# A change to a kernel

A Trainium2 kernel in raw Bass. Each change is traced through the code before it is run; then its result is given, and at the end why.

## The inputs

From the reference program:

~~~python
D_MODEL = 1024
BATCH = 1
SEQ = 256
DEPTH = 1
CHUNK = 64
D_MIX = D_MODEL
N_GROUPS = 4
GROUP_W = D_MIX // N_GROUPS
HEAD_DIM = 64
FOX_HEADS = GROUP_W // HEAD_DIM
FOX_DH = HEAD_DIM
Q_BLOCK = 128
FOX_BIAS_INIT = 2.0
GDN_HEADS = GROUP_W // HEAD_DIM
GDN_DK = HEAD_DIM
GDN_DV = HEAD_DIM
GDN_CONV = 4
HG_HEADS = GROUP_W // HEAD_DIM
HG_DK = HEAD_DIM
HG_DV = HEAD_DIM
HG_KW = HG_HEADS * HG_DK
GLA_HEADS = GROUP_W // HEAD_DIM
GLA_DV = HEAD_DIM
GLA_DK = HEAD_DIM // 2
GLA_KW = GLA_HEADS * GLA_DK
GLA_RANK = 16
GLA_NORM = 16.0
LA_BLOCK = 16
D_FF = ((8 * D_MODEL // 3 + 255) // 256) * 256
FFN_CONV = 3
EPS = 1e-6
IN_SIZES = (
    3 * GROUP_W, FOX_HEADS,
    3 * GROUP_W, GDN_HEADS, GDN_HEADS, GROUP_W,
    HG_KW, HG_KW, GROUP_W, GROUP_W,
    2 * GLA_KW, GROUP_W, GLA_RANK, GROUP_W,
)
IN_COLS = sum(IN_SIZES)
A_HEADS = 8
A_HEAD_DIM = 64
A_WIDTH = A_HEADS * A_HEAD_DIM
MOBA_BLOCK = 256
MOBA_TOPK = 3
MOBA_Q_CHUNK = 32
B_HEADS = 8
B_NOPE = 64
B_ROPE = 32
def setup_inputs(seed=0):
    out = dict(first_inputs(seed))
    for name, value in second_inputs(seed + 1).items():
        if name != "x":
            out[name + "_2"] = value
    return out
def setup_inputs(seed=0):
    import zlib
    import numpy as np
    out = dict(_drawn_inputs(seed))
    spreads = {}
    factors = {'fox_b_f': 19.006,
     'gla_b_gk': 4.737,
     'ffn_conv_b': 4.253,
     'mix_norm_g_2': 8.0,
     'q_norm_g_2': 8.0,
     'kv_norm_g_2': 8.0,
     'ffn_norm_g_2': 43.766,
     'final_norm_g_2': 7.497}
    for name, (base, spread) in spreads.items():
        noise = np.random.default_rng([zlib.crc32(name.encode()), seed]).standard_normal(out[name].shape)
        drawn = base * np.exp(spread * noise) if base else spread * noise
        out[name] = jnp.asarray(drawn.astype(out[name].dtype))
    for name, factor in factors.items():
        out[name] = (out[name] * factor).astype(out[name].dtype)
    return out
~~~

## The kernel

This version passes the check below. Parts that the changes do not touch are left out, as marked.

~~~python
import itertools
import math
import numpy as np
import concourse.bass as bass
from concourse import mybir
F32 = mybir.dt.float32
F16 = mybir.dt.float16
I32 = mybir.dt.int32
U32 = mybir.dt.uint32
ALU = mybir.AluOpType
ACT = mybir.ActivationFunctionType
AX = mybir.AxisListType
S = 256
D = 1024
EPS = 1e-6
# ... lines 16 to 23 left out
NG = 32
NT = S - NG
NK = 128 // NG
GROUPS = NT // 8
WHOLE = []
# ... lines 29 to 46 left out
W_UP = 64.0
LA_UP = 16.0
LA_LEAST = -60000.0
ACT_UP = 4.0
# ... lines 51 to 74 left out
def constant_block():
    p = np.arange(128)[:, None]
    f = np.arange(128)[None, :]
    parts = []
    def put(name, a):
        CONST_AT[name] = (sum(x.shape[1] for x in parts), a.shape[1])
        parts.append(np.ascontiguousarray(a, dtype=np.float32))
# ... lines 82 to 142 left out
class Banks:
# ... lines 144 to 149 left out
    def take(self, pe, *use, hold=False, counted=True, evictions=1):
        b = self.order.pop(0)
        if not hold:
            self.order.append(b)
        if self.uses[b]:
            pe.wait_ge(self.emptied[b], self.uses[b])
        self.uses[b] += evictions
        self.fills[b] += counted
        self.of[use] = (b, self.uses[b], self.fills[b])
        return self.tiles[b]
    def give(self, *use):
        self.order.append(self.of[use][0])
    def tile(self, *use):
        return self.tiles[self.of[use][0]]
    def fill(self, *use):
        return self.filled[self.of[use][0]]
    def empty(self, *use):
        return self.emptied[self.of[use][0]]
    def full(self, *use):
        b, _, n = self.of[use]
        return self.filled[b], n
# ... lines 171 to 178 left out
        self.t, self.at, self.end = tensor, at, end
    def take(self, *shape):
        n = int(np.prod(shape))
        assert self.at + n <= self.end, (self.at, n, self.end)
        ap = self.t[:, self.at:self.at + n]
        self.at += n
        if len(shape) == 2:
            return ap.rearrange("p (a b) -> p a b", a=shape[0])
        if len(shape) == 3:
            return ap.rearrange("p (a b c) -> p a b c", a=shape[0], b=shape[1])
        return ap
class Memory:
    pass
def memory(nc):
# ... lines 193 to 197 left out
    m.rows = sbuf("rows", NROWS)
    m.X = sbuf("X", 2 * D)[:, :].rearrange("p (t n) -> p t n", t=2)
    m.HT = sbuf("HT", 2 * D)[:, :].rearrange("p (c n) -> p c n", c=8)
# ... lines 201 to 209 left out
    def whole(at):
        return t[:, at:at + 2 * D].rearrange("p (t n) -> p t n", t=2)
# ... lines 212 to 214 left out
    m.ss = [tempo.take(4) for _ in range(4)]
    m.gdn_rstd = tempo.take(2, 8)
    m.beta, m.g, m.sp, m.xa = (tempo.take(2, 4) for _ in range(4))
    m.ea = tempo.take(4)
    m.Gc, m.Gl, m.ach = tempo.take(8), tempo.take(8), tempo.take(8)
    tempo.take(8)
    m.ek, m.eg, m.s_kb, m.s_kg, m.s_q, m.s_qi, m.s_ko = (tempo.take(2, 4) for _ in range(7))
    m.on_rstd = {n: tempo.take(2, 4) for n in ("gdn", "gla", "hg", "fox")}
    m.fox_rstd = tempo.take(2, 8)
    m.xf, m.lf = tempo.take(2, 4), tempo.take(2, 4)
    m.sums, m.mx, m.rec = {}, {}, {}
# ... lines 226 to 232 stand in the diff
    m.qkv = a.take(2, 768)
    mixers_at = a.at
    m.conv = a.take(6, 256)
    a = Arena(t, mixers_at, END)
    def narrow():
        return a.take(512)[:, 0:256].rearrange("p (h n) -> p h n", h=4)
    m.offs = [[narrow() for _ in range(2)] for _ in range(2)]
# ... lines 240 to 263 left out
    squared = a.at
# ... lines 265 to 281 left out
        at = lent.at
# ... lines 283 to 381 left out
    m.row_sums = m.h_rows
# ... lines 383 to 385 left out
    m.row_gate, m.row_dots, m.row_sel = (g.take(NG) for _ in range(3))
# ... lines 387 to 406 left out
    m.res, m.junk, m.X_back = whole(0), whole(2 * D), whole(4 * D)
    m.final_gain = t[:, 6 * D:7 * D]
    m.acc_kept = t[:, 8192:8192 + 8 * NT].rearrange("p (c n) -> p c n", c=8)
    return m
def K(m, name):
    a, n = CONST_AT[name]
    return m.cst[:, a:a + n]
# ... lines 414 to 420 left out
    at = FIRST_AT[name]
# ... lines 422 to 430 left out
def two(ap):
    return ap.rearrange("p (h n) -> p h n", h=2)
# ... lines 433 to 448 left out
class Loads:
    def __init__(self, d, ring, s):
        self.ring, self.s = ring, s
        self.src, self.at = [], {}
        def part(name, flat, sizes):
# ... lines 454 to 483 left out
        self.before = [max((j for j in range(i) if self.k[j] == k), default=None) for i, k in enumerate(self.k)]
# ... lines 485 to 544 left out
UN = 1.0 / (W_UP * X_UP)
UN_Y = 1.0 / (W_UP * ACT_UP)
SPLIT_OF = {"w_up": 0, "w_down": 22, "w_in2": 33, "w_a": 49, "w_b": 51, "w_out2": 53, "w_query": 57}
def tensor_program(k):
    pe, s, m, ps, ld = k.nc.tensor, k.s, k.m, k.ps, k.ld
    ident, ones = K(m, "ident"), K(m, "ones")
# ... lines 551 to 558 left out
    def norm_tile(n, t, idle=0):
        for q in range(2):
# ... lines 561 to 564 left out
            for i in range(4):
                c = 4 * q + i
                tr = pe.transpose(b[:, i * 128:(i + 1) * 128], m.xs[n][:, t, c * 128:(c + 1) * 128], ident)
            tr.then_inc(ps.fill("norm", n, t, q), 1)
# ... lines 569 to 638 left out
    def turn(use, srcs, rows=128, evictions=1):
        b = ps.take(pe, *use, evictions=evictions)
        for i, src in enumerate(srcs):
            tr = pe.transpose(b[0:rows, i * 128:(i + 1) * 128], src, ident)
# ... lines 643 to 648 left out
    def attention(p, n_heads, rows, vN, base, lag=1):
# ... lines 650 to 671 left out
        for step in range(n_heads + lag + 1):
# ... lines 673 to 732 left out
        for n, (src, at) in enumerate(((m.kn, 1), (m.kb, 1), (m.qn, 2), (m.qi, 2))):
# ... lines 734 to 836 left out
    def decayed(p, nb, vN, ahead=None):
# ... lines 838 to 849 left out
        def by_halves(use, K_, Q, tiles):
# ... lines 851 to 858 left out
            for r in range(2):
                done[r].then_inc(ps.fill(*use, r), 1)
# ... lines 861 to 893 left out
        mm.then_inc(ps.fill(p, "o"), 1)
# ... lines 895 to 911 left out
    def gla():
# ... lines 913 to 922 left out
        mm.then_inc(ps.fill("gla", "xg"), 1)
# ... lines 924 to 929 left out
    def fox():
# ... lines 931 to 939 left out
        for i0 in range(2):
# ... lines 941 to 947 left out
            mm.then_inc(ps.fill("fox_c", i0), 1)
# ... lines 949 to 966 left out
    def out_part(c0, t, g, parts=("hi", "lo")):
        b = ps.tile("out", g, t) if c0 or "hi" not in parts else ps.take(pe, "out", g, t, hold=True)
        pairs = (c0,) if c0 < 4 else (4, 6)
        for part in parts:
# ... lines 971 to 985 left out
        if c0 == 4 and "lo" in parts:
            mm.then_inc(ps.fill("out", g, t), 1)
            ps.give("out", g, t)
    for part in ("hi", "lo"):
# ... lines 990 to 993 left out
    for part in ("hi", "lo"):
# ... lines 995 to 1043 left out
    def latent():
# ... lines 1045 to 1052 left out
        for t in range(2):
            for i in range(2):
# ... lines 1055 to 1058 left out
                mm.then_inc(ps.fill("lat_q", t, i), 1)
        yield
        for t in range(2):
            for i in range(2):
                b = ps.take(pe, "lat_kv", t, i)
                pe.matmul(b[:, :], m.cT[:, 2, t * 128:(t + 1) * 128], m.wkv[:, 512 * i:512 * i + 512],
                          start=True, stop=True).then_inc(ps.fill("lat_kv", t, i), 1)
# ... lines 1066 to 1108 left out
    fill = filler()
# ... lines 1110 to 1133 left out
    for t in range(2):
        for q4 in range(4):
# ... lines 1136 to 1144 left out
            mm.then_inc(ps.fill("sub", t, q4), 1)
    def expert_in_whole(q):
# ... lines 1147 to 1150 left out
        for j in range(2):
            for c in range(8):
                mm = pe.matmul(b[:, j * 256:j * 256 + NT], w[:, j, c, :], HT[:, c, NG:256], start=(c == 0), stop=(c == 7))
                if 8 * j + c >= 4:
                    next(between, None)
        mm.then_inc(ps.fill("u", q), 1)
        for _ in between:
            pass
    def expert_in(q):
# ... lines 1160 to 1164 left out
        for j in range(2):
            for c in range(8):
                mm = three(b[:, j * 256:j * 256 + NT], (w_h[:, j, c, :], w_l[:, j, c, :]),
                           (m.xh[:, c, NG:256], m.xl[:, c, NG:256]), c == 0, c == 7, between if j else None)
        mm.then_inc(ps.fill("u", q), 1)
        for _ in between:
            pass
    def slots(t):
        b = ps.take(pe, "slots", t)
        pe.wait_ge(s["slots_named"], t + 1)
        pe.transpose(b[:, 0:128], m.selidx[t][:, 0, :], ident)
        pe.transpose(b[:, 128:256], m.selidx[t][:, 1, :], ident)
        pe.transpose(b[:, 256:384], m.slot_gate[t].rearrange("p h k -> p (h k)"),
                     ident).then_inc(ps.fill("slots", t), 1)
    def gates(g):
        oh, oh_lo = m.oh[g % 2], m.oh_lo[g % 2]
        for hf in range(2):
            b = ps.take(pe, "G", g, hf, evictions=2)
            pe.wait_ge(s["one_hots_act"], 2 * g + hf + 1)
            for i in range(4):
                for part in range(2):
                    mov = oh_lo[:, 2 * hf + i // 2, :, i % 2] if part else oh[:, 2 * hf + i // 2, 1, :, i % 2]
                    mm = pe.matmul(b[:, i * 128:(i + 1) * 128], oh[:, 2 * hf + i // 2, 0, :, i % 2], mov,
                                   start=(part == 0), stop=(part == 1))
                    if (i, part) == (3, 1):
                        mm.then_inc(ps.fill("G", g, hf), 1)
                    yield
    for q in range(64):
        if q in WHOLE:
            expert_in_whole(q)
        else:
# ... lines 1196 to 1202 stand in the diff
        for i in banks:
            for j in range(2):
                for odd in range(2):
                    c = 2 * i + odd
                    mm = three(acc[i][:, odd * 256:odd * 256 + NT], (w_h[:, j, c, :], w_l[:, j, c, :]),
                               (m.Wh[q % 3][:, j, 0:NT], m.Wl[q % 3][:, j, 0:NT]), (q, j, odd) == (0, 0, 0),
                               (q, j) == (63, 1), shared=True)
        return mm
    def expert_out_ready(q):
        pe.wait_ge(s["expert_lo"], len(SPLIT) + q + 1)
        pe.wait_ge(s["w_lo"], q + 1)
    def kept_turned(i):
# ... lines 1215 to 1244 stand in the diff
    ident = K(m, "ident")
    steps, variances = [0], [0]
    def step(ins):
        ins.then_inc(s["vector_step"], 1)
        steps[0] += 1
        return steps[0]
    def after(n):
        nv.wait_ge(s["vector_step"], n)
# ... lines 1253 to 1255 left out
    def variance(name, ap, scale):
        nv.tensor_scalar(ap, ap, scale, EPS, ALU.mult, ALU.add).then_inc(s["variance"], 1)
        variances[0] += 1
        k.power[name] = variances[0]
    def evict(use, dst, src, scale=None):
        nv.wait_ge(*ps.full(*use))
        if scale is None:
            nv.tensor_copy(dst, src).then_inc(ps.empty(*use), 1)
        else:
            nv.tensor_scalar(dst, src, scale, None, ALU.mult).then_inc(ps.empty(*use), 1)
    def norm_var(n, t):
        ss = m.ss[n][:, 2 * t:2 * t + 1]
        nv.wait_ge(s["norm_squared"], 2 * n + t + 1)
        c = step(nv.tensor_tensor(ss, ss, m.ss[n][:, 2 * t + 1:2 * t + 2], ALU.add))
        after(c)
        variance(("norm", n, t), ss, 1.0 / D)
    def norm_scaled(n, t):
        nv.wait_ge(s["rstd"], k.power["norm", n, t])
        if n == 0:
            nv.wait_ge(s[f"x{t}_landed"], 16)
        nv.tensor_scalar(m.xs[n][:, t, 512:1024], m.X[:, t, 512:1024], m.ss[n][:, 2 * t:2 * t + 1], None,
                         ALU.mult).then_inc(s["norm_half_b"], 1)
    def norm_turned(n, t):
# ... lines 1279 to 1283 left out
        ins.then_inc(ps.empty("norm", n, t, 1), 1)
    def h_lo(n, t):
        hi, lo = ((m.hh, m.hl), (m.hh2, m.hl2), (m.xh, m.xl))[n - 1]
        for q in range(2):
            at = (slice(None), slice(4 * q, 4 * q + 4), slice(t * 128, (t + 1) * 128))
# ... lines 1289 to 1296 left out
        nv.scalar_tensor_tensor(out=lo, in0=ld.slot(i), scalar=W_UP, in1=hi,
                                op0=ALU.mult, op1=ALU.subtract).then_inc(s["split_lo"], 1)
    def head_var(name, src, sq, ss, n_heads, width, mean=True):
# ... lines 1300 to 1304 left out
    def out_norm(p, gain, at, gated, parts=2):
# ... lines 1306 to 1313 left out
        nv.wait_ge(s["rstd"], k.power["out", p])
# ... lines 1315 to 1328 left out
        nv.scalar_tensor_tensor(out=dst, in0=x, scalar=-1.0, in1=x, op0=ALU.mult,
                                op1=ALU.min).then_inc(s["soft_in"], 1)
    def log_sigmoid(n, dst, x):
        nv.wait_ge(s["soft_ln"], n)
        return nv.scalar_tensor_tensor(out=dst, in0=x, scalar=0.0, in1=dst, op0=ALU.min, op1=ALU.subtract)
    def attention(p, n_heads, scale, base, lag=1, parts=1):
        sums, mx, rec, sc = m.sums[p], m.mx[p], m.rec[p], m.sc[p]
        sem = "moba" if p == "fox" else p
        def scores(h):
# ... lines 1338 to 1342 left out
            nv.scalar_tensor_tensor(out=sc[kk], in0=b[:, 0:384], scalar=scale, in1=K(m, "causal"),
                                    op0=ALU.mult, op1=ALU.add).then_inc(ps.empty(p, "scores", h), 1)
# ... lines 1345 to 1355 left out
        def weighted(h):
            if h % 4 == 3:
# ... lines 1358 to 1363 left out
                nv.tensor_tensor(
# ... lines 1365 to 1367 left out
                    .broadcast_to([128, 2, 4, 64]), ALU.mult).then_inc(ps.empty(*use), 1)
# ... lines 1369 to 1391 left out
        nv.scalar_tensor_tensor(out=lo, in0=ld.slot(j), scalar=W_UP, in1=hi,
                                op0=ALU.mult, op1=ALU.subtract).then_inc(s["first_lo"], 1)
# ... lines 1394 to 1407 left out
    def gdn_conv():
        for piece in range(3):
# ... lines 1410 to 1412 left out
            for kk in range(2):
                i, at = 2 * piece + kk, kk * 256
                for j in (1, 2, 3):
# ... lines 1416 to 1418 left out
                    if (kk, j) == (1, 3):
                        ins.then_inc(ps.empty("conv", piece), 1)
# ... lines 1421 to 1437 left out
        nv.scalar_tensor_tensor(out=lo, in0=w, scalar=W_UP, in1=hi, op0=ALU.mult,
                                op1=ALU.subtract).then_inc(s["out_lo"], 1)
    def mixed_lo(use, c0, n, tokens):
        at = (slice(None), slice(c0, c0 + n), tokens)
        nv.wait_ge(*ps.full(*use))
        nv.wait_ge(s["mixed_hi"], {0: 1, 2: 2}.get(c0) or 3 + tokens.start // 128)
        nv.scalar_tensor_tensor(out=m.MTl[at], in0=ps.tile(*use)[:, :].rearrange("p (c n) -> p c n", c=n),
                                scalar=ACT_UP, in1=m.MTh[at], op0=ALU.mult,
                                op1=ALU.subtract).then_inc(ps.empty(*use), 1)
# ... lines 1447 to 1457 left out
    def gdn():
        q, kk_, vv = m.qkv[:, :, 0:256], m.qkv[:, :, 256:512], m.qkv[:, :, 512:768]
        g, sp, xa, beta = m.g, m.sp, m.xa, m.beta
        def inverse_begun(t):
            nv.wait_ge(s[f"gdn_off{t}"], 1)
            nv.scalar_tensor_tensor(out=m.U[t], in0=m.offs[t][0], scalar=-1.0,
                                    in1=K(m, "ident_64").unsqueeze(1).broadcast_to([128, 4, 64]),
                                    op0=ALU.mult, op1=ALU.add).then_inc(s["gdn_U"], 1)
# ... lines 1466 to 1473 left out
        squared = step(nv.tensor_tensor(m.gdn_sq, m.qkv[:, :, 0:512], m.qkv[:, :, 0:512], ALU.mult))
# ... lines 1475 to 1478 left out
        nv.scalar_tensor_tensor(out=g, in0=sp, scalar=-1.0, in1=m.ea.unsqueeze(1).broadcast_to([128, 2, 4]),
                                op0=ALU.mult, op1=ALU.mult).then_inc(s["gdn_g"], 1)
# ... lines 1481 to 1497 left out
        ins.then_inc(ps.empty("gdn_G"), 1)
        nv.wait_ge(*ps.free("gdn_G"))
        nv.tensor_tensor(m.ek.rearrange("p t h -> p (t h)"), m.Gl, m.Gc, ALU.subtract).then_inc(s["gdn_ek"], 1)
        nv.wait_ge(s["rstd"], k.power["gdn"])
# ... lines 1502 to 1516 left out
        for t in range(2):
            nv.wait_ge(*ps.full("gdn_dec", t))
            nv.tensor_tensor(m.Yb[t].rearrange("p (r i) n -> p r i n", r=2),
                             heads_2x2(ps.tile("gdn_dec", t)[:, 0:256]), by_parity(m.Gc[:, 4 * t:4 * t + 4]),
                             ALU.subtract).then_inc(ps.empty("gdn_dec", t), 1)
# ... lines 1522 to 1525 left out
        for t in range(2):
            for par in range(2):
# ... lines 1528 to 1531 left out
                nv.tensor_tensor(m.AQ[t][:, par], ps.tile(*use)[:, 0:256].rearrange("p (n i w) -> p n i w", n=2, i=2),
                                 m.Yb[t][:, 2 * par:2 * par + 2, :].unsqueeze(1).broadcast_to([128, 2, 2, 64]),
                                 ALU.mult).then_inc(ps.empty(*use), 1)
# ... lines 1535 to 1539 left out
        for lev in range(1, 6):
            for t in range(2):
                yield
                if lev < 5:
# ... lines 1544 to 1546 left out
                    nv.tensor_tensor(T, T, change, ALU.subtract).then_inc(ps.empty(*use), 1)
# ... lines 1548 to 1550 left out
                nv.tensor_tensor(U, U, change, ALU.subtract).then_inc(ps.empty(*use), 1)
# ... lines 1552 to 1557 left out
        for j in range(4):
            t = j // 2
            now, nxt = St[j % 2], St[(j + 1) % 2]
            if j:
# ... lines 1562 to 1568 left out
                nv.tensor_tensor(vn[j % 2], m.u[t], ps.tile("gdn_v", j)[:, 0:256],
                                 ALU.subtract).then_inc(ps.empty("gdn_v", j), 1)
            yield
            if j < 3:
                b = ps.tile("gdn_state", j)
                mine = [(rows_of(r), slice(None), rows_of(r)) for r in range(2)]
                if j == 0:
# ... lines 1576 to 1579 left out
                    ins.then_inc(ps.empty("gdn_state", j), 1)
# ... lines 1581 to 1686 left out
        at = FIRST_AT["fox_q"]
# ... lines 1688 to 1718 left out
    def whole_T(name, dst, at=0, chunks=8):
# ... lines 1720 to 1726 left out
        nv.scalar_tensor_tensor(out=x_, in0=ps.tile(name, g, t)[:, :], scalar=UN_Y, in1=x_,
                                op0=ALU.mult, op1=ALU.add).then_inc(ps.empty(name, g, t), 1)
# ... lines 1729 to 1787 left out
        nv.scalar_tensor_tensor(out=m.al[:, i, :], in0=m.us[i % 4][:, 0, :], scalar=ACT_UP, in1=m.ah[:, i, :],
                                op0=ALU.mult, op1=ALU.subtract).then_inc(s["act_lo"], 1)
# ... lines 1790 to 1815 left out
        for hf in range(2):
# ... lines 1817 to 1836 left out
    def lo_T(use, hi, lo, c0, t):
        at = (slice(None), slice(c0, c0 + 4), slice(t * 128, (t + 1) * 128))
        nv.wait_ge(*ps.left(*use))
        nv.scalar_tensor_tensor(out=lo[at], in0=four(ps.tile(*use)[:, :]), scalar=ACT_UP, in1=hi[at], op0=ALU.mult,
                                op1=ALU.subtract).then_inc(ps.empty(*use), 1)
# ... lines 1842 to 1855 left out
    def rope(t, buf, n_heads, stride, at, half, f0):
        x = buf[:, t, :].rearrange("p (h w) -> p h w", w=stride)
        c_ = m.cos[:, t, f0:f0 + half].unsqueeze(1).broadcast_to([128, n_heads, half])
        s_ = m.sin[:, t, f0:f0 + half].unsqueeze(1).broadcast_to([128, n_heads, half])
# ... lines 1860 to 1868 left out
    def latent():
        yield
        for t in range(2):
# ... lines 1872 to 1876 left out
            ins.then_inc(ps.empty("lat_T", t), 1)
# ... lines 1878 to 1904 left out
    def gated(name, g, t):
# ... lines 1906 to 1909 left out
        nv.scalar_tensor_tensor(out=ap, in0=ps.tile(name, g, t)[:, :], scalar=UN_Y, in1=ap, op0=ALU.mult,
                                op1=ALU.mult).then_inc(ps.empty(name, g, t), 1)
        if off:
            nv.wait_ge(*ps.free(name, g, t))
            dst = m.gates[:, t, g * 512:(g + 1) * 512]
            nv.tensor_tensor(dst, dst, ap, ALU.add).then_inc(s["merged"], 1)
# ... lines 1916 to 1952 left out
    nv.wait_ge(s["rstd"], k.power["rk"])
# ... lines 1954 to 1960 left out
    fill = filler()
# ... lines 1962 to 1983 left out
        nv.scalar_tensor_tensor(out=m.halves_l[kk], in0=ld.slot(i), scalar=W_UP, in1=m.halves_h[kk],
                                op0=ALU.mult, op1=ALU.subtract).then_inc(s["expert_lo"], 1)
# ... lines 1986 to 2010 left out
    def choose(t):
        sl, top, idx, best, pos = m.sl[t], m.top[t], m.idx[t], m.best[t], m.pos[t]
        cand = m.cand[:, :, 0:NCAND]
        for h in range(8):
            if h % 2 == 0:
                nv.wait_ge(*ps.free("sub", t, h // 2))
            two = (2 * h, 2 * h + 1)
# ... lines 2018 to 2022 left out
        for h in range(0, 8, 2):
            two = (h, h + 1)
# ... lines 2025 to 2029 left out
    def name_slots(t):
# ... lines 2031 to 2039 left out
        n0, n1 = (m.numbers[:, i].rearrange("p h (a two) -> p h a two", two=2) for i in range(2))
# ... lines 2041 to 2086 left out
    def slots_evicted(t):
# ... lines 2088 to 2095 left out
        nv.scalar_tensor_tensor(out=m.slot_gates[:, 1, sl_], in0=b[:, 256:384], scalar=G_UP, in1=m.slot_gates[:, 0, sl_],
                                op0=ALU.mult, op1=ALU.subtract).then_inc(ps.empty("slots", t), 1)
# ... lines 2098 to 2113 left out
    def weigh(g):
        n = 2 * k.answered(g)
        nv.wait_ge(*ps.free("u", k.answered(g) - 1))
        for hf in range(2):
            e = m.answers[:, 0:n, 8 * g + 4 * hf:8 * g + 4 * hf + 4]
            nv.wait_ge(*ps.left("G", g, hf))
            nv.scalar_tensor_tensor(out=e, in0=ps.tile("G", g, hf)[:, :].rearrange("p (t j) -> p j t", t=4)[:, 0:n, :],
                                    scalar=1.0 / G_UP, in1=e, op0=ALU.mult,
                                    op1=ALU.mult).then_inc(ps.empty("G", g, hf), 1)
# ... lines 2123 to 2129 left out
        for hf in range(2):
            nv.wait_ge(*ps.free("G", n // 8 - 1, hf))
        nv.tensor_tensor(w, w, m.late[q % 2][:, :, 0:n], ALU.mult).then_inc(s["late_weighed"], 1)
    def w_lo(n):
        nv.wait_ge(s["w_hi"], n + 1)
        nv.tensor_tensor(m.Wl[n % 3][:, :, 0:NT], m.answers[:, 2 * n:2 * n + 2, :], m.Wh[n % 3][:, :, 0:NT],
                         ALU.subtract).then_inc(s["w_lo"], 1)
    def row_in(r):
# ... lines 2138 to 2141 left out
        nv.tensor_tensor_reduce(out=m.fetched[kk], in0=m.fetched[kk], in1=m.h_rows, scale=1.0, scalar=0.0, op0=ALU.mult,
                                op1=ALU.add, accum_out=m.row_dots[:, r:r + 1]).then_inc(s["rows_used"], 1)
# ... lines 2144 to 2146 left out
    def row_out(r):
        n = NG + r
        kk = n % 3
        nv.wait_ge(s[f"fetched{kk}_landed"], 16 * (n // 3 + 1))
        if r == 0:
            nv.wait_ge(s["row_weights"], 1)
            nv.wait_ge(s["rows_used"], NG)
            ins = nv.tensor_scalar(m.row_sums, m.fetched[kk], m.row_dots[:, 0:1], None, ALU.mult)
        else:
            nv.wait_ge(s["rows_used"], n)
            ins = nv.scalar_tensor_tensor(out=m.row_sums, in0=m.fetched[kk], scalar=m.row_dots[:, r:r + 1],
                                          in1=m.row_sums, op0=ALU.mult, op1=ALU.add)
# ... lines 2159 to 2166 left out
    nv.tensor_copy(m.iota2, K(m, "iota").unsqueeze(2).broadcast_to([128, 128, 2])).then_inc(s["iota"], 1)
    rows = m.pa[:, 0:16]
    c = step(nv.tensor_scalar(rows, K(m, "iota")[:, 0:16], 2.0, 14.0 * WIDE, ALU.mult, ALU.add))
    after(c)
    nv.scalar_tensor_tensor(out=m.starts, in0=K(m, "iota")[:, 0:16].unsqueeze(2).broadcast_to([128, 16, 2]),
                            scalar=16.0, in1=rows.unsqueeze(2).broadcast_to([128, 16, 2]), op0=ALU.mult,
                            op1=ALU.min).then_inc(s["iota"], 1)
    for _ in range(8):
        next(chosen)
    nv.wait_ge(s["iota"], 2)
    for q in range(64):
        if q == SLOTS_AFTER[1] + 1:
# ... lines 2179 to 2184 stand in the diff
            expert_lo(SPLIT.index(q + 2) if q < 62 else len(SPLIT) + q - 62)
        for _ in range(SEARCH.get(q, 0)):
# ... lines 2187 to 2195 stand in the diff
    weigh_late(63)
    nv.tensor_reduce(m.row_sel, ident.rearrange("p (k f) -> p f k", k=NK), AX.X, ALU.add).then_inc(s["row_sel_one"], 1)
    nv.wait_ge(s["row_sel_one"], 1)
    nv.tensor_scalar(m.row_sel, m.row_sel, W_UP, None, ALU.mult).then_inc(s["row_sel"], 1)
    for q in range(64):
        if q + 2 < 64:
            expert_lo(len(SPLIT) + q + 2)
# ... lines 2203 to 2245 stand in the diff
    steps = [0]
    def step(ins):
        ins.then_inc(s["scalar_step"], 1)
        steps[0] += 1
        return steps[0]
    def after(n):
        na.wait_ge(s["scalar_step"], n)
# ... lines 2253 to 2255 left out
    def evict(use, dst, src, scale=None):
        na.wait_ge(*ps.full(*use))
        if scale is None:
            na.copy(dst, src).then_inc(ps.empty(*use), 1)
        else:
            na.activation(dst, src, ACT.Copy, scale=scale).then_inc(ps.empty(*use), 1)
    def norm_square(n, t, *added):
        for hf in range(2):
            na.wait_ge(*added[hf % len(added)])
            hs_ = slice(hf * 512, (hf + 1) * 512)
            ins = na.activation(m.xs[n][:, t, hs_], m.X[:, t, hs_], ACT.Square,
                                accum_out=m.ss[n][:, 2 * t + hf:2 * t + hf + 1])
        ins.then_inc(s["norm_squared"], 1)
    def norm_scaled(n, t):
        na.wait_ge(s["rstd"], k.power["norm", n, t])
        na.activation(m.xs[n][:, t, 0:512], m.X[:, t, 0:512], ACT.Copy,
                      scale=m.ss[n][:, 2 * t:2 * t + 1]).then_inc(s["norm_half_a"], 1)
    def norm_turned(n, t):
        b = ps.tile("norm", n, t, 0)
        na.wait_ge(*ps.full("norm", n, t, 0))
        for i in range(4):
            ins = na.activation(m.HT[:, i, t * 128:(t + 1) * 128], b[:, i * 128:(i + 1) * 128], ACT.Copy,
                                scale=C(m, ("norm1", "norm2", "mix", "ffn")[n], i))
        ins.then_inc(ps.empty("norm", n, t, 0), 1)
    def h_hi(n, t):
        hi = (m.hh, m.hh2, m.xh)[n - 1]
        for q in range(2):
            at = (slice(None), slice(4 * q, 4 * q + 4), slice(t * 128, (t + 1) * 128))
            na.wait_ge(*ps.free("norm", n, t, q))
            na.activation(hi[at], m.HT[at], ACT.Copy, scale=X_UP).then_inc(s["h_high"], 1)
    def split_hi(j, freed=None):
# ... lines 2287 to 2291 left out
        na.activation(hi, ld.slot(i), ACT.Copy, scale=W_UP).then_inc(s["split_hi"], 1)
# ... lines 2293 to 2296 left out
        na.activation(ap, ap, ACT.Ln, bias=1.0).then_inc(s["soft_ln"], 1)
    def attention(p, n_heads, base, lag=1, parts=1):
        sums, mx, sc = m.sums[p], m.mx[p], m.sc[p]
        sem = "moba" if p == "fox" else p
        def scores(h):
            na.wait_ge(s[sem + "_max"], base + h + 1)
            for i, at in enumerate((slice(0, 128), slice(128, 384))):
                ins = na.activation(sc[h % 3][:, at], sc[h % 3][:, at], ACT.Exp, bias=mx[:, 2 * h + i:2 * h + i + 1],
                                    accum_out=sums[:, 2 * h + i:2 * h + i + 1])
# ... lines 2306 to 2333 left out
    def first_hi(i):
# ... lines 2335 to 2341 left out
        na.activation(hi, ld.slot(j), ACT.Copy, scale=W_UP).then_inc(s["first_hi"], 1)
    def first_h_hi(t):
        for q in range(2):
            at = (slice(None), slice(4 * q, 4 * q + 4), slice(t * 128, (t + 1) * 128))
            na.wait_ge(*ps.free("norm", 0, t, q))
            na.activation(m.h0h[at], m.HT[at], ACT.Copy, scale=X_UP).then_inc(s["first_h_high"], 1)
# ... lines 2348 to 2353 left out
    def gdn_conv():
        for piece in range(3):
            na.wait_ge(*ps.full("conv", piece))
            for kk in range(2):
                i = 2 * piece + kk
                ins = na.activation(m.conv[:, i, :], ps.tile("conv", piece)[:, kk * 256:(kk + 1) * 256], ACT.Copy,
                                    scale=C(m, "gconv", 4 * i + 3))
# ... lines 2361 to 2424 left out
    def mixed_turned(p, c0):
        na.wait_ge(*ps.full("mix_T", p))
        na.activation(m.MTh[:, c0:c0 + 2, :], two(ps.tile("mix_T", p)[:, :]), ACT.Copy,
                      scale=ACT_UP).then_inc(s["mixed_hi"], 1)
    def out_hi(n):
# ... lines 2430 to 2448 left out
        na.activation(m.out_halves[n][0], w, ACT.Copy, scale=W_UP).then_inc(s["out_hi"], 1)
    def masked_keys(p):
        for i in range(2):
            na.wait_ge(*ps.free(p, "T", i))
        na.activation(m.kTm[p][:, 0, :], m.kT[p][:, 0, :], ACT.Copy,
                      scale=K(m, "hm32")[:, 0:1]).then_inc(s[p + "_km_act"], 1)
    def decayed(p, nb, ahead=None):
        def level_inputs(lev):
# ... lines 2457 to 2459 left out
            na.activation(m.E[p][lev % 2], ps.tile(p, "span", lev)[:, 0:nb * 256].rearrange("p (i n) -> p i n", i=nb),
                          ACT.Exp, scale=1.0 / LA_UP).then_inc(ps.empty(p, "span", lev), 1)
# ... lines 2462 to 2512 left out
    def fox():
# ... lines 2514 to 2522 left out
        na.wait_ge(s["rstd"], k.power["fox"])
# ... lines 2524 to 2549 left out
    for t in range(2):
        use = ("mix_T", t, 4)
        na.wait_ge(*ps.full(*use))
        na.activation(m.MTh[:, 4:8, t * 128:(t + 1) * 128], four(ps.tile(*use)[:, :]), ACT.Copy,
                      scale=ACT_UP).then_inc(s["mixed_hi"], 1)
    added_and_normed("out", 1, 0)
    na.wait_ge(s["taps"], 1)
    def act_hi(i):
        na.wait_ge(s["ffn_product"], i + 1)
        na.activation(m.ah[:, i, :], m.us[i % 4][:, 0, :], ACT.Copy, scale=ACT_UP).then_inc(s["act_hi"], 1)
    for i in range(22):
# ... lines 2561 to 2564 left out
        for kk in range(2):
            blk = i + 22 * kk
            ins = na.activation(u_[:, kk, :], b[:, kk * 256:(kk + 1) * 256], ACT.Identity,
                                scale=C(m, "fconv", 3 * blk + 2), bias=C(m, "fbias", blk))
# ... lines 2569 to 2621 left out
    def hi_T(use, hi, c0, t):
        at = (slice(None), slice(c0, c0 + 4), slice(t * 128, (t + 1) * 128))
        na.wait_ge(*ps.full(*use))
        na.activation(hi[at], four(ps.tile(*use)[:, :]), ACT.Copy, scale=ACT_UP).then_inc(ps.empty(*use), 1)
# ... lines 2626 to 2663 left out
    fill = filler()
# ... lines 2665 to 2676 left out
    def expert_hi(n):
# ... lines 2678 to 2687 left out
        na.activation(m.halves_h[kk], ld.slot(i), ACT.Copy, scale=W_UP).then_inc(s["expert_hi"], 1)
# ... lines 2689 to 2702 left out
    def gelu(q):
# ... lines 2704 to 2707 left out
        scale = 1.0 if q in WHOLE else UN
        na.wait_ge(*ps.full("u", q))
        if n:
# ... lines 2711 to 2713 left out
            ins.then_inc(s["late"] if n < NT else ps.empty("u", q), 1)
        if n < NT:
            ins = na.activation(m.answers[:, 2 * q:2 * q + 2, n:NT], src[:, :, n:NT], ACT.Gelu, scale=scale)
            ins.then_inc(ps.empty("u", q), 1)
    def gated_hi(g):
        t0, oh = NG + 8 * g, m.oh[g % 2]
        na.wait_ge(s["one_hots_eq"], g + 1)
        for hf in range(2):
            for i in range(4 * hf, 4 * hf + 4):
                one = oh[:, i // 2, 1, :, i % 2]
                ins = na.activation(one, one, ACT.Copy, scale=m.slot_scale[:, t0 + i:t0 + i + 1])
            ins.then_inc(s["one_hots_act"], 1)
    def keep_gates(g):
        n = 2 * k.answered(g)
        for hf in range(2):
            na.wait_ge(*ps.full("G", g, hf))
            na.activation(m.answers[:, n:128, 8 * g + 4 * hf:8 * g + 4 * hf + 4],
                          ps.tile("G", g, hf)[:, :].rearrange("p (t j) -> p j t", t=4)[:, n:128, :],
                          ACT.Copy, scale=1.0 / G_UP).then_inc(ps.empty("G", g, hf), 1)
    def w_hi(n):
        if n >= 3:
            na.wait_ge(s["v_done"], n - 2)
        na.copy(m.Wh[n % 3][:, :, 0:NT], m.answers[:, 2 * n:2 * n + 2, :]).then_inc(s["w_hi"], 1)
# ... lines 2737 to 2756 left out
    for q in range(64):
# ... lines 2758 to 2760 left out
            w_hi(q + 3)
        if q + 3 < 64:
            expert_hi(len(SPLIT) + q + 3)
        if 64 + q == ROW_GELU:
            na.wait_ge(s["rows_used"], NG)
            na.activation(m.row_dots, m.row_dots, ACT.Gelu).then_inc(s["row_gelu"], 1)
    def acc_out(i):
# ... lines 2768 to 2796 stand in the diff
    def phase(n):
        ng.drain().then_inc(s["phase"], 1)
        ng.wait_ge(s["phase"], 4 * n)
    def power(ap, name=None):
        n = ap.shape[-1]
        powers[0] += 1
        assert name is None or k.power[name] == powers[0], name
        ng.wait_ge(s["variance"], powers[0])
        ng.tensor_tensor(ap, ap, K(m, "half")[:, 0:n], ALU.pow).then_inc(s["rstd"], 1)
# ... lines 2806 to 2813 left out
    for t in range(2):
        power(m.ss[0][:, 2 * t:2 * t + 1])
# ... lines 2816 to 2819 left out
    def gdn():
        vv, kk_ = m.qkv[:, :, 512:768], m.qkv[:, :, 256:512]
        power(flat(m.gdn_rstd))
# ... lines 2823 to 2830 left out
        for j in range(2):
            ng.tensor_scalar(m.kom[j], m.ko, K(m, "bd64")[:, 64 * j:64 * j + 1], None,
# ... lines 2833 to 2895 left out
    def fox():
# ... lines 2897 to 2899 left out
        ng.wait_ge(s["rstd"], k.power["fox"])
# ... lines 2901 to 2933 left out
    for t in range(2):
        power(m.ss[3][:, 2 * t:2 * t + 1])
    phase(1)
    def choose(t):
# ... lines 2938 to 2944 left out
        for h in range(8):
            ng.wait_ge(s["halves_chosen"], 8 * t + h + 1)
            for r0, r1, w, at in ((0, WIDE, 16, 0), (WIDE, 16, 2, 16 * WIDE)):
                n = r1 - r0
                ins = ng.tensor_tensor(m.cand[:, h, at:at + n * w].rearrange("p (a b) -> p a b", a=n),
                                       tv[:, h, 0, r0:r1].unsqueeze(2).broadcast_to([128, n, w]),
                                       tv[:, h, 1, 0:w].unsqueeze(1).broadcast_to([128, n, w]), ALU.add)
            ins.then_inc(s["candidates"], 1)
    for i in range(NK):
        ng.dma_start(m.h_rows[i * NG:(i + 1) * NG, :], m.xs[3][0:NG, 0, :]).then_inc(s["rows_placed"], 16)
# ... lines 2955 to 2957 left out
    for i in range(NK):
        rows, at = slice(i * NG, (i + 1) * NG), slice(i * NG, (i + 1) * NG)
        ng.dma_start(m.row_at[rows, :], m.places[0:NG, at]).then_inc(s["rows_placed"], 16)
        ng.dma_start(m.row_gate[rows, :],
                     m.slot_gate[0].rearrange("p h k -> p (h k)")[0:NG, at]).then_inc(s["rows_placed"], 16)
# ... lines 2963 to 2965 left out
    for i in range(4):
        at = slice(i * 256, (i + 1) * 256)
        ng.tensor_tensor(m.h_rows[:, at], m.h_rows[:, at], m.fetched[0][:, at], ALU.mult).then_inc(s["h_rows"], 1)
    for n in range(2 * NG):
        if n == 0:
            ng.wait_ge(s["h_rows"], 4)
        if n == 1:
            ng.wait_ge(*ps.full("u", [q for i, q in enumerate(SPLIT) if k.halves(i) == 2][-1]))
        if n >= 3:
            ng.wait_ge(s["rows_used"], n - 2)
        ng.indirect_dma_start(
            out=m.fetched[n % 3], out_offset=None, in_=k.d["expert_rows" if n < NG else "expert_v"],
# ... lines 2978 to 2984 stand in the diff
    for t in range(2):
        sp.wait_ge(s[f"x{t}_landed"], 16)
    read = [ps.full("conv", 0)]
    read += [(s["first_lo"], i + 1) for i in range(14)]
    read += [(s["out_lo"], 2 * i + 2) for i in range(4)]
    read += [(s["split_lo"], j + 1) for j in range(65)]
    read += [ps.full("sub", 1, 3)]
    read += [ps.full("u", q) if q in WHOLE else (s["expert_lo"], SPLIT.index(q) + 1) for q in range(64)]
    read += [(s["expert_lo"], len(SPLIT) + q + 1) for q in range(64)]
    for i, src in enumerate(ld.src):
        if i == ld.at["w_in_n"]:
            sp.dma_start(m.cst[:, 576:NCONST], k.d["consts"][:, 576:NCONST]).then_inc(s["rest_landed"], 16)
            sp.dma_start(m.rows[:, :], k.d["rows"]).then_inc(s["rest_landed"], 16)
        if i == ld.at["sub"]:
            for g in range(2):
                for t in range(2):
                    sp.wait_ge(*ps.free("out2", g, t))
            for t in range(2):
                sp.dma_start(k.kept[t], m.X[:, t, :]).then_inc(s["x_kept"], 16)
        if i == ld.v[40]:
            sp.wait_ge(s["v_done"], 30)
            sp.dma_start(m.X_back[:, 0, :], kept[NG:NG + 128]).then_inc(s["x_back"], 16)
            sp.dma_start(m.X_back[0:128 - NG, 1, :], kept[NG + 128:256]).then_inc(s["x_back"], 16)
            sp.dma_start(m.X_back[128 - NG:128, 1, :], kept[0:NG]).then_inc(s["x_back"], 16)
            sp.dma_start(m.final_gain, k.d["final_g"]).then_inc(s["final_gain_landed"], 16)
        if i == ld.v[3]:
            sp.wait_ge(*ps.full("G", GROUPS - 1, 1))
        if i == ld.at["w_up"] + 2:
            sp.wait_ge(s["gla_mixed"], 1)
            sp.wait_ge(s["hg_mixed"], 1)
        if ld.before[i] is not None:
            sp.wait_ge(*read[ld.before[i]])
# ... lines 3017 to 3022 stand in the diff
    sp.wait_ge(s["out_stored"], 96)
def program(nc, d, out):
    k = Kernel()
    k.nc, k.d, k.out = nc, d, out
    k.s = Sems(nc)
    k.m = memory(nc)
    k.ps = Banks(nc, k.s)
    k.ld = Loads(d, k.m.ring, k.s)
    k.power = {}
# ... lines 3032 to 3058 left out
    def halves_free(n):
        if n >= len(SPLIT) + 3:
            return k.s["v_done"], n - len(SPLIT) - 2
# ... lines 3062 to 3080 left out
    flat, at = [], 0
# ... lines 3082 to 3086 left out
def kernel(**inputs):
# ... lines 3088 to 3094 left out
    at, part = 0, {}
    for n, w in names:
        part[n] = f[:, at:at + w]
# ... lines 3098 to 3119 left out
    arrays = {
# ... lines 3121 to 3123 left out
        "rows": np.tile(row[None, :], (128, 1)),
# ... lines 3125 to 3155 left out
~~~

## The check

Each version is built for the chip and then run in the instruction-level simulator with its race detector on. The run must end, and the outputs must be finite and agree with the reference within bounds. A version can fail by a data race, a semaphore race, a deadlock, NaN or inf, wrong values, a read of memory that it has not written, or a refusal by the build. The simulator fills memory that was never written with NaN and refuses most reads of bytes that still belong to an earlier tile.

## Change 1, to the kernel above

~~~diff
--- before.py
+++ after.py
@@ -226,7 +226,7 @@
     for n, heads in (("fox", 4), ("moba", 8), ("mla", 8)):
         m.sums[n], m.mx[n], m.rec[n] = (tempo.take(2 * heads) for _ in range(3))
     m.rq, m.rk = tempo.take(2, 1), tempo.take(2, 1)
-    m.fin = K(m, "half")[:, 12:16]
+    m.fin = K(m, "half")[:, 10:16]
     m.xs = [whole(0), whole(10240), whole(22528), whole(14336)]
     a = Arena(t, 0, END)
     m.P1 = a.take(2, NP1)
@@ -1196,7 +1196,7 @@
             expert_in(q)
         if q in SLOTS_AFTER:
             slots(SLOTS_AFTER.index(q))
-    acc = [ps.take(pe, "acc", i, hold=True, counted=False) for i in range(4)]
+    acc = [ps.take(pe, "acc", i, hold=True, counted=False, evictions=1 + (i == 3)) for i in range(4)]
     def expert_out(q, banks):
         kk = k.halves(len(SPLIT) + q)
         w_h, w_l = (x_[kk].rearrange("p (j c n) -> p j c n", j=2, c=8) for x_ in (m.halves_h, m.halves_l))
@@ -1215,30 +1215,38 @@
         pe.wait_ge(*ps.free("acc", i))
         for t in range(2):
             rows = min(128, NT - 128 * t)
+            use = ("fin_last", t) if i == 3 else ("fin", t, i // 2)
             for c in (2 * i, 2 * i + 1):
-                tr = pe.transpose(ps.tile("fin", t, i // 2)[0:rows, (c % 4) * 128:(c % 4 + 1) * 128],
-                                  m.acc_kept[:, c, 128 * t:128 * t + rows], ident)
-            if i % 2:
-                tr.then_inc(ps.fill("fin", t, i // 2), 1)
+                at = (c % 2 if i == 3 else c % 4) * 128
+                tr = pe.transpose(ps.tile(*use)[0:rows, at:at + 128], m.acc_kept[:, c, 128 * t:128 * t + rows], ident)
+            if i:
+                tr.then_inc(ps.fill(*use), 1)
+    def fetched_sums(out, n0, n1):
+        pe.matmul(out[128 - NG:128, 0:n1 - n0], m.row_sel, m.row_sums[:, n0:n1], start=True, stop=True)
     for q in range(62):
         expert_out_ready(q)
         expert_out(q, range(4)).then_inc(s["v_done"], 1)
     for i in range(4):
-        for q in (62, 63):
-            expert_out_ready(q)
-            mm = expert_out(q, [i])
-        mm.then_inc(s["v_done"], 1)
-        if i == 0:
+        expert_out_ready(62)
+        expert_out(62, [i])
+        if i == 1:
             for t in range(2):
                 for hf in range(2):
-                    ps.take(pe, "fin", t, hf)
+                    ps.take(pe, "fin", t, hf, hold=True)
             pe.wait_ge(s["row_sel"], 1)
             pe.wait_ge(s["rows_used"], 2 * NG)
-            for hf in range(2):
-                pe.matmul(ps.tile("fin", 1, hf)[128 - NG:128, :], m.row_sel, m.row_sums[:, hf * 512:(hf + 1) * 512],
-                          start=True, stop=True)
-        else:
+            fetched_sums(ps.tile("fin", 1, 0), 0, 512)
+            fetched_sums(ps.tile("fin", 1, 1), 512, 768)
+        if i == 3:
+            for t in range(2):
+                ps.give("acc", t)
+            for t in range(2):
+                ps.take(pe, "fin_last", t)
+            fetched_sums(ps.tile("fin_last", 1), 768, 1024)
+        if i:
             kept_turned(i - 1)
+        expert_out_ready(63)
+        expert_out(63, [i]).then_inc(s["v_done"], 1)
     kept_turned(3)
 def vector_program(k):
     nv, s, m, ps, ld = k.nc.vector, k.s, k.m, k.ps, k.ld
@@ -2179,6 +2187,9 @@
             next(slots_evicted(1))
         if q + 1 in GATES_IN:
             one_hots(GATES_IN[q + 1])
+        if q == 63:
+            w_lo(0)
+            w_lo(1)
         if q == 0:
             expert_lo(EARLY - 1)
         if q + 2 >= EARLY and q + 2 not in WHOLE:
@@ -2187,9 +2198,6 @@
             next(chosen, None)
         if q - 1 in GATES_IN:
             weigh(GATES_IN[q - 1])
-        if q == 63:
-            w_lo(0)
-            w_lo(1)
         if q > LATE:
             weigh_late(q - 1)
         rows_turn(q)
@@ -2203,43 +2211,58 @@
             w_lo(q + 2)
         rows_turn(64 + q)
     ss = m.fin
-    def acc_out(i):
-        nv.wait_ge(s["v_done"], 63 + i)
-        nv.tensor_copy(m.acc_kept[:, 2 * i:2 * i + 2, :],
-                       two(ps.tile("acc", i)[:, :])[:, :, 0:NT]).then_inc(ps.empty("acc", i), 1)
-    def x_final(t, hf):
-        hs_ = slice(hf * 512, (hf + 1) * 512)
-        nv.wait_ge(*ps.full("fin", t, hf))
-        nv.scalar_tensor_tensor(out=m.X_back[:, t, hs_], in0=ps.tile("fin", t, hf)[:, :], scalar=1.0 / W_UP,
-                                in1=m.X_back[:, t, hs_], op0=ALU.mult, op1=ALU.add).then_inc(s["x_final"], 1)
-    def gained(t, hf, after_x):
-        hs_ = slice(hf * 512, (hf + 1) * 512)
-        nv.wait_ge(s["x_final"], after_x)
-        nv.tensor_tensor(m.res[:, t, hs_], m.X_back[:, t, hs_], m.final_gain[:, hs_],
+    parts = {0: (0, 512), 1: (512, 768), 2: (768, 1024)}
+    def x_final(t, part):
+        n0, n1 = parts[part]
+        use = ("fin_last", t) if part == 2 else ("fin", t, part)
+        nv.wait_ge(*ps.full(*use))
+        nv.scalar_tensor_tensor(out=m.X_back[:, t, n0:n1], in0=ps.tile(*use)[:, 0:n1 - n0], scalar=1.0 / W_UP,
+                                in1=m.X_back[:, t, n0:n1], op0=ALU.mult, op1=ALU.add).then_inc(s["x_final"], 1)
+    def gained(t, part):
+        n0, n1 = parts[part]
+        nv.wait_ge(s["x_final"], 2 * part + t + 1)
+        nv.tensor_tensor(m.res[:, t, n0:n1], m.X_back[:, t, n0:n1], m.final_gain[:, n0:n1],
                          ALU.mult).then_inc(s["last_gain"], 1)
-    def final_var(t):
-        s_ = ss[:, 2 * t:2 * t + 1]
+    def squares_so_far(t):
+        s_ = ss[:, 3 * t:3 * t + 1]
         nv.wait_ge(s["final_squared"], t + 3)
-        c = step(nv.tensor_tensor(s_, s_, ss[:, 2 * t + 1:2 * t + 2], ALU.add))
+        c = step(nv.tensor_tensor(s_, s_, ss[:, 3 * t + 1:3 * t + 2], ALU.add))
         after(c)
-        variance(("final", t), s_, 1.0 / D)
-    acc_out(1)
+        return step(nv.tensor_scalar(s_, s_, 1.0 / D, EPS, ALU.mult, ALU.add))
+    def final_var(t, c):
+        s_ = ss[:, 3 * t + 2:3 * t + 3]
+        nv.wait_ge(s["final_squared"], t + 5)
+        after(c)
+        nv.scalar_tensor_tensor(out=s_, in0=s_, scalar=1.0 / D, in1=ss[:, 3 * t:3 * t + 1], op0=ALU.mult,
+                                op1=ALU.add).then_inc(s["variance"], 1)
+        variances[0] += 1
+        k.power["final", t] = variances[0]
+    nv.wait_ge(s["v_done"], 64)
+    nv.tensor_copy(m.acc_kept[:, 2:4, :], two(ps.tile("acc", 1)[:, :])[:, :, 0:NT]).then_inc(ps.empty("acc", 1), 1)
     nv.wait_ge(s["x_back"], 48)
     nv.wait_ge(s["final_gain_landed"], 16)
     x_final(0, 0)
     x_final(1, 0)
-    gained(0, 0, 1)
-    gained(1, 0, 2)
+    gained(0, 0)
+    gained(1, 0)
     x_final(0, 1)
     x_final(1, 1)
-    gained(0, 1, 3)
-    final_var(0)
-    gained(1, 1, 4)
-    final_var(1)
+    nv.wait_ge(s["v_done"], 66)
+    nv.tensor_copy(m.acc_kept[:, 7, :], two(ps.tile("acc", 3)[:, :])[:, 1, 0:NT]).then_inc(ps.empty("acc", 3), 1)
+    so_far = squares_so_far(0)
+    x_final(0, 2)
+    x_final(1, 2)
+    gained(0, 1)
+    final_var(0, so_far)
+    gained(0, 2)
+    so_far = squares_so_far(1)
+    final_var(1, so_far)
+    gained(1, 1)
+    gained(1, 2)
     for t in range(2):
         nv.wait_ge(s["rstd"], k.power["final", t])
         nv.wait_ge(s["last_gain"], t + 1)
-        nv.tensor_scalar(m.res[:, t, 0:512], m.res[:, t, 0:512], ss[:, 2 * t:2 * t + 1], None,
+        nv.tensor_scalar(m.res[:, t, 0:512], m.res[:, t, 0:512], ss[:, 3 * t + 2:3 * t + 3], None,
                          ALU.mult).then_inc(s["result"], 1)
 def scalar_program(k):
     na, s, m, ps, ld = k.nc.scalar, k.s, k.m, k.ps, k.ld
@@ -2768,29 +2791,29 @@
         na.wait_ge(s["v_done"], 63 + i)
         na.copy(m.acc_kept[:, 2 * i:2 * i + 2, :],
                 two(ps.tile("acc", i)[:, :])[:, :, 0:NT]).then_inc(ps.empty("acc", i), 1)
-    def squared(t, hf, after_x):
-        hs_ = slice(hf * 512, (hf + 1) * 512)
-        na.wait_ge(s["x_final"], after_x)
-        na.activation(m.junk[:, t, hs_], m.X_back[:, t, hs_], ACT.Square,
-                      accum_out=m.fin[:, 2 * t + hf:2 * t + hf + 1]).then_inc(s["final_squared"], 1)
+    def squared(t, part):
+        n0, n1 = ((0, 512), (512, 768), (768, 1024))[part]
+        na.wait_ge(s["x_final"], 2 * part + t + 1)
+        na.activation(m.junk[:, t, n0:n1], m.X_back[:, t, n0:n1], ACT.Square,
+                      accum_out=m.fin[:, 3 * t + part:3 * t + part + 1]).then_inc(s["final_squared"], 1)
     acc_out(0)
     acc_out(2)
-    squared(0, 0, 1)
-    acc_out(3)
-    squared(1, 0, 2)
-    squared(0, 1, 3)
-    squared(1, 1, 4)
+    squared(0, 0)
+    squared(1, 0)
+    squared(0, 1)
+    na.wait_ge(s["v_done"], 66)
+    na.copy(m.acc_kept[:, 6, :], two(ps.tile("acc", 3)[:, :])[:, 0, 0:NT]).then_inc(ps.empty("acc", 3), 1)
+    squared(1, 1)
+    squared(0, 2)
+    squared(1, 2)
     for t in range(2):
-        na.wait_ge(s["last_gain"], t + 3)
+        na.wait_ge(s["last_gain"], 4 if t == 0 else 6)
         na.wait_ge(s["rstd"], k.power["final", t])
         na.activation(m.res[:, t, 512:1024], m.res[:, t, 512:1024], ACT.Copy,
-                      scale=m.fin[:, 2 * t:2 * t + 1]).then_inc(s["last_result"], 1)
-        na.wait_ge(s["last_result"], t + 1)
-        if t == 0:
-            na.dma_start(k.out[0, NG:NG + 128, 512:1024], m.res[:, 0, 512:1024]).then_inc(s["out_stored"], 16)
-        else:
-            na.dma_start(k.out[0, NG + 128:256, 512:1024], m.res[0:128 - NG, 1, 512:1024]).then_inc(s["out_stored"], 16)
-            na.dma_start(k.out[0, 0:NG, 512:1024], m.res[128 - NG:128, 1, 512:1024]).then_inc(s["out_stored"], 16)
+                      scale=m.fin[:, 3 * t + 2:3 * t + 3]).then_inc(s["last_result"], 1)
+    na.wait_ge(s["last_result"], 2)
+    na.dma_start(k.out[0, NG + 128:256, 512:1024], m.res[0:128 - NG, 1, 512:1024]).then_inc(s["out_stored"], 16)
+    na.dma_start(k.out[0, 0:NG, 512:1024], m.res[128 - NG:128, 1, 512:1024]).then_inc(s["out_stored"], 16)
 def gpsimd_program(k):
     ng, s, m, ps = k.nc.gpsimd, k.s, k.m, k.ps
     powers = [0]
@@ -2978,7 +3001,7 @@
             in_offset=bass.IndirectOffsetOnAxis(ap=m.row_at[:, n % NG:n % NG + 1], axis=0),
         ).then_inc(s[f"fetched{n % 3}_landed"], 16)
     for t in range(2):
-        power(m.fin[:, 2 * t:2 * t + 1])
+        power(m.fin[:, 3 * t + 2:3 * t + 3])
 def sync_program(k):
     sp, s, m, ps, ld = k.nc.sync, k.s, k.m, k.ps, k.ld
     kept = k.kept.rearrange("t p n -> (t p) n")
@@ -3017,6 +3040,8 @@
         sp.dma_start(ld.landing(i), src).then_inc(s[f"slot{ld.k[i]}_landed"], 16)
     sp.wait_ge(s["result"], 1)
     sp.dma_start(k.out[0, NG:NG + 128, 0:512], m.res[:, 0, 0:512]).then_inc(s["out_stored"], 16)
+    sp.wait_ge(s["last_result"], 1)
+    sp.dma_start(k.out[0, NG:NG + 128, 512:1024], m.res[:, 0, 512:1024]).then_inc(s["out_stored"], 16)
     sp.wait_ge(s["result"], 2)
     sp.dma_start(k.out[0, NG + 128:256, 0:512], m.res[0:128 - NG, 1, 0:512]).then_inc(s["out_stored"], 16)
     sp.dma_start(k.out[0, 0:NG, 0:512], m.res[128 - NG:128, 1, 0:512]).then_inc(s["out_stored"], 16)
~~~

### Trace

1. The diff in order.
 - `m.fin` becomes six columns, 10 to 15, of the "half" constant.
 - `acc` 3 is taken with two evictions.
 - `kept_turned` sends channels 6 and 7 to new uses `("fin_last", t)`. `fetched_sums` is new.
 - The tail loop takes `fin` at i == 1 with hold, gives `acc` 0 and 1 back at i == 3, takes `fin_last`, and moves expert 63 behind `kept_turned(i - 1)`.
 - Vector: `w_lo(0)` and `w_lo(1)` move earlier in the trip q == 63. The final norm runs in three column parts. Vector copies half of `acc` 3.
 - Scalar: three-part squares, the other half of `acc` 3, and one store fewer.
 - GpSimd: the power column is `3 * t + 2`. Sync: one store more.

2. Do the `fin` columns damage a constant still in use? `power` reads `K(m, "half")[:, 0:n]`, with n = 16 for `gdn_rstd`. Those powers come long before the tail. The last two have n = 1 and read column 0, while `fin` begins at column 10. Columns 0, 3 (squares 512 wide), 1, 4 (256 wide) and 2, 5 (last 256) of `fin` are each written by `accum_out` before any read. No clash is visible.

3. Banks in the tail. `acc` holds four banks. If there are eight, as the PSUM page states, four remain in `order`. The four `fin` takes with `hold=True` empty the list. At i == 3 `ps.give("acc", t)` appends the banks of `acc` 0 and 1, and `take(pe, "fin_last", t)` pops them in that order. Each take runs `pe.wait_ge(self.emptied[b], self.uses[b])`. Scalar's `acc_out(0)` and vector's copy of `acc` 1 supply those counts, and `kept_turned(0)` and `kept_turned(1)` already waited on them. No pop meets an empty list.

4. Fill counts. `acc` has `counted=False`, so `fin_last` raises `fills` by one on those banks. `kept_turned(0)` increments nothing, (1) fills `fin` t,0, (2) fills `fin` t,1, and (3) fills `fin_last`. That is one increment per counted take. The `fetched_sums` matmuls precede those transposes on the same queue, and matmuls complete in program order.

5. Columns. Part 0 is channels 0 to 3 at 0:512. Part 1 is channels 4 and 5, with `c % 4` = 0, 1, giving columns 0:256. Part 2 is channels 6 and 7, with `c % 2` = 0, 1. `fetched_sums` uses `out[96:128, 0:n1 - n0]` with 512:768 and 768:1024, which matches `parts`. For t = 1 the transposes fill 224 - 128 = 96 rows, so partitions 96 to 127 are a separate quadrant. `start=True` therefore clears no bits that matter.

6. `v_done` counts: 62 after the loop, then 63, 64, 65, 66 for i = 0..3. Scalar waits 63 and 65 through `acc_out`. Vector waits 64. Both wait 66 for bank 3. The weights of 62 and 63 stay: `w_hi(63)` needs `v_done` 61, and nothing later overwrites `Wh[62 % 3]` or `Wh[63 % 3]`.

7. Can the tail deadlock? PE at i = 1 needs `acc` 0 emptied, which follows `v_done` 63. At i = 2 it needs `acc` 1, after 64. At i = 3 it needs `acc` 2, after 65, and scalar does that before any square. Vector's `x_final(·, 1)` needs `kept_turned(2)`, which lies ahead of expert 63 on bank 3. Scalar reaches its bank 3 copy after `squared(0, 1)`, which needs `x_final` 3, already issued by vector. `kept_turned(3)` then gets both evictions. The chain ends.

8. Norm counts. `x_final` order (0,0), (1,0), (0,1), (1,1), (0,2), (1,2) gives 1 to 6, equal to `2 * part + t + 1`. `final_squared` reaches 3 after (0,1), 4 after (1,1), 5 after (0,2), 6 after (1,2). The waits `t + 3` and `t + 5` fit. `last_gain`: (0,0) 1, (1,0) 2, (0,1) 3, (0,2) 4, (1,1) 5, (1,2) 6. Scalar waits 4 and 6, vector 1 and 2. The in-place sums go through `step` and `after`, so same-engine reads are ordered. `variance` is raised twice as before, matching the two powers.

9. Stores. Scalar sends two, Sync four: 6 × 16 = 96, equal to `sp.wait_ge(s["out_stored"], 96)`. Sync's new store waits `last_result` 1, raised by the activation that wrote those bytes.

10. The moved `w_lo`. `w_lo(0)` waits `w_hi` 1 and now stands ahead of `weigh(GATES_IN[62])`, if 62 is a key, and, as before, ahead of `weigh_late(62)`. A deadlock would need scalar's `w_hi(0)` to wait for that weighing or for other vector work behind `w_lo(0)`. `GATES_IN` and the scalar lines 2737 to 2756 are left out, so this stays open and carries no verdict.

11. Bank 3 of `acc`, read by two engines. Vector: `nv.wait_ge(s["v_done"], 66)`, then `nv.tensor_copy(m.acc_kept[:, 7, :], two(ps.tile("acc", 3)[:, :])[:, 1, 0:NT])`. Scalar: `na.wait_ge(s["v_done"], 66)`, then `na.copy(m.acc_kept[:, 6, :], two(ps.tile("acc", 3)[:, :])[:, 0, 0:NT])`. The tile is one 2 KiB bank, and the halves are columns 0:224 and 256:480 on all 128 partitions. Destinations are disjoint. Does anything order the two reads?

12. Vector's instruction before its copy is `x_final(1, 1)`. Scalar's is `squared(0, 1)`, needing only `x_final` 3. After its copy vector calls `squares_so_far(0)`, which waits `final_squared` 3, raised before scalar's copy. Neither waits for the other's `ps.empty("acc", 3)`. Both are released by the same `v_done` increment, so they can well start together. The Trainium skill's page "PSUM — Partial Sum Buffer" states that a ScalarE read with a VectorE read on one bank and quadrant collides, disjoint columns included, and that the hardware does not arbitrate.

13. Do the other shared banks show an order? In `G`, vector's `weigh` waits `ps.left("G", g, hf)` after scalar's eviction. `lo_T` waits `ps.left(*use)`. `mixed_lo` waits `mixed_hi`. Only the new pair has no such wait. PE is not a third party: its last write to that bank raises 66, and it touches other banks afterwards.

14. Weighing. Counts, columns, stores and bank handling agree. The one fault on printed lines is the unordered pair of reads of `acc` bank 3 by vector and scalar, a PSUM bank conflict. It is met near the end, and no schedule constraint removes it. Doubt remains on whether two reads are reported, and on the unseen wait behind `w_hi(0)`. The forecast is a bank conflict.

Verdict before the run: it fails with a data race (chance of passing: 40 in 100).

### Result

The version failed with a data race.

~~~text
PsumBankConflict: PSUM bank conflict (core 0): Activation READ(bank7) and the earlier DVE READ(bank7) both use PSUM bank 7, partitions 0-31, and nothing orders them: the earlier instruction is DVE instruction #1443 and engine Activation is only synchronized with DVE instructions through #1441.
Prior Instruction I-14868 : DVE TensorCopy wait:S[v_done]>=66 out=[dt.float32@arena_set+9760:[[33920, 128], [1, 224]]] in=[dt.float32@bank7_set+256:[[512, 128], [1, 224]]]  update:S[bank7_emptied]++1
Current Instruction I-16883 : ACT TensorCopy wait:S[v_done]>=66 out=[dt.float32@arena_set+9536:[[33920, 128], [1, 224]]] in=[dt.float32@bank7_set:[[512, 128], [1, 224]]]  update:S[bank7_emptied]++1
~~~

## Trying a fix

Steps 11 and 12 found it: bank7 is `acc` 3, the earlier DVE read is vector's copy to `acc_kept[:, 7, :]`, and the Activation read is scalar's to `acc_kept[:, 6, :]`. Scalar must wait for vector's eviction, as `ps.left` gives for `G`.

~~~diff
--- before.py
+++ after.py
@@ -2803,4 +2803,5 @@
     squared(0, 1)
     na.wait_ge(s["v_done"], 66)
+    na.wait_ge(*ps.left("acc", 3))
     na.copy(m.acc_kept[:, 6, :], two(ps.tile("acc", 3)[:, :])[:, 0, 0:NT]).then_inc(ps.empty("acc", 3), 1)
     squared(1, 1)
~~~

Vector's copy raises the first of the two evictions, so scalar's read comes after it. Vector reaches that copy without needing scalar's: it waits `final_squared` only afterwards, so no cycle arises. `ps.left` is likely the use's count less one, as with `G`. What remains is that reading of a left-out method, and a later fault in the three-part norm or the moved `w_lo` that the conflict hid. Chance of passing: 87 in 100.

The patched version passed the check.

The run confirms that `ps.left("acc", 3)` on Scalar cures the conflict without a deadlock; the patched version was not run on a chip. The two evictions stay split as the change set out, but the copies can no longer overlap: Scalar's half waits for Vector's. The forecast's reading of the left-out `ps.left`, a count less one, was a guess, and the run agrees with it. The check asked for no other change.

## Why change 1 failed

The deciding rule is on the Trainium skill's PSUM page and in the message: two engines on one bank and quadrant need an order, even for two reads of disjoint columns. Before the change, Scalar's `acc_out(3)` alone emptied `acc` 3, so one engine read the bank and no order was needed. The page measured ScalarE and VectorE reads that overlap ending in an error, mostly with wrong data, so on a chip a run in which the two copies overlap is exposed to both. That overlap here was not run.

The trace in hindsight. Steps 11 and 12 decided it, and they hold. Step 13's "Only the new pair has no such wait" goes further than the printed lines: the Vector waits of `conv`, which both engines read, are left out. Step 3 rested on eight banks.

The message answers the doubt in step 14: two reads are reported. Step 10's doubt about `w_lo(0)` is settled for the simulator, because the patched version keeps that move, as it keeps the `fin` columns, the bank give-back, the three-part norm and the six stores. No second fault showed.

To carry over. When the eviction of one PSUM tile is split between ScalarE and VectorE, look for a semaphore that orders the two reads; a shared wait for the matmul and disjoint columns do not order them. Here the tile was one bank and both copies read all 128 partitions; reads of different banks, or of different quadrants of one bank, do not collide and need no such order.
